# A change to a kernel

A Trainium2 kernel in raw Bass. Each change is traced through the code before it is run; then its result is given, and at the end why.

## The inputs

From the reference program:

~~~python
D_MODEL = 2048
BATCH = 1
SEQ = 256
DEPTH = 1
DEC_BATCH = 8
DEC_SEQ = 8
PAST_LEN = 256
PAGE_SIZE = 128
HEAD_DIM = 128
NSA_HEADS = 8
NSA_KV_HEADS = 2
NSA_GROUP = NSA_HEADS // NSA_KV_HEADS
CMP_LEN = 32
CMP_STRIDE = 16
SEL_BLOCK = 64
SEL_TOP_N = 16
WINDOW = 512
FORCE_BONUS = 1.0e4
MOBA_HEADS = 4
MOBA_BLOCK = 256
MOBA_TOP_K = 3
MEM_HEADS = 4
N_MEM = 256
NSA_Q_BLOCK = 64
MOBA_Q_BLOCK = 32
NSA_WIDTH = NSA_HEADS * HEAD_DIM
NSA_KV_WIDTH = NSA_KV_HEADS * HEAD_DIM
MOBA_WIDTH = MOBA_HEADS * HEAD_DIM
MEM_WIDTH = MEM_HEADS * HEAD_DIM
N_BRANCH = 3
IN_SPLITS = (NSA_WIDTH, 2 * NSA_KV_WIDTH, 2 * NSA_KV_WIDTH, 2 * NSA_KV_WIDTH, 3 * NSA_HEADS, NSA_WIDTH,
             MOBA_WIDTH, 2 * MOBA_WIDTH, MOBA_WIDTH, MEM_WIDTH, MEM_WIDTH, N_BRANCH * D_MODEL)
IN_WIDTH = sum(IN_SPLITS)
RMS_EPS = 1e-6
NEG_INF = -1e30
kernel_name = 'hybrid_nsa_moba_memory_step'
_drawn_inputs = setup_inputs
def setup_inputs(seed: int = 0) -> dict:
    key = jax.random.key(seed)
    ks = jax.random.split(key, 24)
    f32 = jnp.float32
    n_pages = PAST_LEN // PAGE_SIZE
    n_pool = (5 * DEC_BATCH * n_pages + 3) // 4
    win_rows = min(WINDOW, PAST_LEN)
    def nrm(k, shape, scale):
        return jax.random.normal(k, shape, f32) * scale
    page_table = jax.random.permutation(ks[0], n_pool)[:DEC_BATCH * n_pages].reshape(DEC_BATCH, n_pages).astype(jnp.int32)
    return {
        'x_prompt': nrm(ks[1], (BATCH, SEQ, D_MODEL), 1.0),
        'x_sample': nrm(ks[2], (DEC_BATCH, DEC_SEQ, D_MODEL), 1.0),
        'cache_cmp_kv': nrm(ks[3], (DEPTH, n_pool, PAGE_SIZE, 2, NSA_KV_HEADS, HEAD_DIM), 1.0),
        'cache_sel_kv': nrm(ks[4], (DEPTH, n_pool, PAGE_SIZE, 2, NSA_KV_HEADS, HEAD_DIM), 1.0),
        'cache_moba_kv': nrm(ks[5], (DEPTH, n_pool, PAGE_SIZE, 2, MOBA_HEADS, HEAD_DIM), 1.0),
        'cache_win_kv': nrm(ks[6], (DEPTH, DEC_BATCH, win_rows, 2, NSA_KV_HEADS, HEAD_DIM), 1.0),
        'cache_mem_kv': nrm(ks[7], (DEPTH, DEC_BATCH, N_MEM, 2, MEM_HEADS, HEAD_DIM), 1.0),
        'page_table': page_table,
        'mem_prompt': nrm(ks[8], (BATCH, N_MEM, D_MODEL), 1.0),
        'norm_g': 1.0 + nrm(ks[9], (DEPTH, D_MODEL), 0.1),
        'w_in': nrm(ks[10], (DEPTH, D_MODEL, IN_WIDTH), D_MODEL ** -0.5),
        'phi_pos': nrm(ks[11], (DEPTH, 2, CMP_LEN, HEAD_DIM), 0.1),
        'phi_w1': nrm(ks[12], (DEPTH, 2, CMP_LEN, HEAD_DIM, HEAD_DIM), (CMP_LEN * HEAD_DIM) ** -0.5),
        'phi_w2': nrm(ks[13], (DEPTH, 2, HEAD_DIM, HEAD_DIM), HEAD_DIM ** -0.5),
        'mem_norm_g': 1.0 + nrm(ks[14], (DEPTH, D_MODEL), 0.1),
        'w_mem_kv': nrm(ks[15], (DEPTH, D_MODEL, 2 * MEM_WIDTH), D_MODEL ** -0.5),
        'w_br_nsa': nrm(ks[16], (DEPTH, NSA_WIDTH, D_MODEL), NSA_WIDTH ** -0.5),
        'w_br_moba': nrm(ks[17], (DEPTH, MOBA_WIDTH, D_MODEL), MOBA_WIDTH ** -0.5),
        'w_br_mem': nrm(ks[18], (DEPTH, MEM_WIDTH, D_MODEL), MEM_WIDTH ** -0.5),
        'w_out': nrm(ks[19], (DEPTH, D_MODEL, D_MODEL), D_MODEL ** -0.5),
        'final_norm_g': 1.0 + nrm(ks[20], (D_MODEL,), 0.1),
    }
def setup_inputs(seed=0):
    import zlib
    import numpy as np
    out = dict(_drawn_inputs(seed))
    spreads = {}
    factors = {'phi_pos': 5.805}
    for name, (base, spread) in spreads.items():
        noise = np.random.default_rng([zlib.crc32(name.encode()), seed]).standard_normal(out[name].shape)
        drawn = base * np.exp(spread * noise) if base else spread * noise
        out[name] = jnp.asarray(drawn.astype(out[name].dtype))
    for name, factor in factors.items():
        out[name] = (out[name] * factor).astype(out[name].dtype)
    return out
~~~

## The kernel

This version passes the check below. Parts that the changes do not touch are left out, as marked.

~~~python
import numpy as np
import concourse.bass as bass
from concourse import mybir
from contextlib import ExitStack
P = 128
D_MODEL, SEQ, DEC_BATCH, DEC_SEQ, PAST, PAGE = 2048, 256, 8, 8, 256, 128
HD, NSA_H, GROUPS, MOBA_H, MEM_H, N_MEM = 128, 8, 2, 4, 4, 256
REP = NSA_H // GROUPS
CMP_LEN, CMP_STRIDE = 32, 16
N_CMP = SEQ // CMP_STRIDE - 1
EPS = 1e-6
NEG = -1e30
KB = D_MODEL // P
N_SMP = DEC_BATCH * DEC_SEQ
TOK = SEQ + N_SMP
HEADS = NSA_H + MOBA_H + MEM_H
PAGES = PAST // PAGE
KEYS_S = PAST + DEC_SEQ
SEQS = DEC_BATCH + 1
SCALE = HD ** -0.5
W_CMP, W_SEL, W_WIN, W_GN = 1024, 1536, 2048, 2560
W_ZN, W_QB, W_KB, W_ZB, W_QM, W_ZM, W_GM = 2584, 3608, 4120, 5144, 5656, 6168, 6680
# ... lines 23 to 28 stand in the diff
ALU = mybir.AluOpType
ACT = mybir.ActivationFunctionType
AX = mybir.AxisListType.X
class Chain:
    def __init__(self, eng, sem):
        self.eng, self.sem, self.n, self.reg, self.per, self.at = eng, sem, 0, None, 0, 0
    def loop(self, reg, per):
        self.reg, self.per, self.at = reg, per, 0
# ... lines 37 to 39 left out
        self.reg, self.at = None, 0
    def add(self, ins):
        self.at += 1
        ins.then_inc(self.sem, 1)
        return self.n + self.at if self.reg is None else self.reg * self.per + (self.n + self.at)
    def wait(self, mark):
        self.eng.wait_ge(self.sem, mark)
    def link(self, ins):
        self.wait(self.add(ins))
    def settle(self):
        self.n, self.at = self.n + self.at, 0
def build(nc, A):
    ctx = ExitStack()
    with ctx:
        def sem(name):
            return ctx.enter_context(nc.semaphore(name))
        BASE = 16512
        LIMIT = 229344
        ctx.enter_context(nc.sbuf_tensor("arena", [P, (LIMIT - BASE) // 4 - 64], f32))
        top = [BASE]
        def at(name, shape, dt, offset):
            size = 4 * int(np.prod(shape[1:]))
            assert offset % 32 == 0 and offset + size <= LIMIT - 64, (name, offset, size)
            return nc.alloc_sbuf_tensor_at(name, shape, dt, offset=offset)
        def fixed(name, shape, dt=f32):
            t = at(name, shape, dt, top[0])
            top[0] += -(-4 * int(np.prod(shape[1:])) // 32) * 32
            return t
        raw = fixed("raw", [P, 2, KB, P])
        w_hi = fixed("w_hi", [P, 2, KB, P], f32r)
        w_lo = fixed("w_lo", [P, 2, KB, P], f32r)
        h_hi = fixed("h_hi", [P, KB, TOK], f32r)
        h_lo = fixed("h_lo", [P, KB, TOK], f32r)
        ident = fixed("ident", [P, P])
        ones = fixed("ones", [P, P])
        gains = fixed("gains", [P, 3, KB])
# ... lines 76 to 85 left out
        st = fixed("st", [P, 16])
# ... lines 87 to 94 left out
        F = top[0]
        Z_, O_, Q_, K_, V_, G_ = F, F + 20480, F + 40960, F + 61440, F + 81920, F + 94208
        x_t = at("x_t", [P, KB, TOK], f32, Z_)
# ... lines 98 to 111 left out
        inv_m = at("inv_m", [P, N_MEM], f32, G_ + 7168)
        w_gn = at("w_gn", [P, KB, NGP], f32, G_ + 8192)
        fold = at("fold", [P, NGP], f32, G_ + 10240)
        hx = at("hx", [P, 2, 288], f32, G_ + 7168)
        he = at("he", [P, 2, 288], f32, G_ + 9472)
        z_t = at("z_t", [P, HEADS, TOK], f32, Z_)
        o_t = at("o_t", [P, HEADS, TOK], f32, O_)
# ... lines 119 to 126 stand in the diff
        p_x = fixed("p_x", [P, 2, SEQ])
        assert top[0] <= K_ + 4 * 4 * TOK
        top[0] = G_ + 4608
        pt_ab = fixed("pt_ab", [P, 2, 512])
        pt_x = fixed("pt_x", [P, 2, SEQ])
        vc_g = fixed("vc_g", [P, P])
        z_tmp = fixed("z_tmp", [P, TOK])
        p_c = at("p_c", [P, 2, P], f32, Z_ + 15 * 4 * TOK)
        top[0] = K_
# ... lines 136 to 143 left out
        top[0] = V_
# ... lines 145 to 149 left out
        top[0] = G_
# ... lines 151 to 156 left out
        top[0] = G_ + 4608
        vs_new = fixed("vs_new", [P, 8 * P])
        ptb = [fixed(f"ptb{n}", [P, 3, P]) for n in range(2)]
        top[0] = used_up
        oz = fixed("oz", [P, 2, TOK])
        g12 = fixed("g12", [P, 2, 2, TOK])
        assert top[0] <= F
# ... lines 164 to 175 stand in the diff
        vnew_dram = nc.dram_tensor("vnew_scratch", [N_SMP, 8 * P], f32, kind="Internal").ap()
        def two(name):
            return [sem(f"{name}{u}") for u in range(2)]
        raw_ready, hi_ready, lo_ready, mm_done, w_free = [two(n) for n in ("raw_ready", "hi_ready", "lo_ready", "mm_done", "w_free")]
        v_out, g12_rdy = two("v_out"), two("g12_rdy")
        m_in, x_in, raw0_in, raw1_in = [[sem(f"{name}{n}") for n in range(4)] for name in ("m_in", "x_in", "raw0_in", "raw1_in")]
        v_raw_in = [sem(f"v_raw_in{n}") for n in range(4)]
        v_hi_rdy, v_lo_rdy = sem("v_hi_rdy"), sem("v_lo_rdy")
        (gains_in, ones_rdy, wg0_rdy, hi1_rdy, lo1_rdy, x_squared, m_squared, x_summed, m_summed, ss_done, rms_v, rms_r, hi_x, lo_x, hi_m, lo_m, gn_in, gn_rdy, gn_done, gn_copied,
         consts_in, g_turned, g_tanh, g_rows, pages_in, cmp_in, pos_in, own_cmp, hid_x, hid_e, hid_rdy, kc_done,
         kc_rdy, v_turned, v_rows_rdy, kv_out, gate_wr, gate_rd, vnew_wr, win_wr) = [sem(n) for n in (
             "gains_in ones_rdy wg0_rdy hi1_rdy lo1_rdy x_squared m_squared x_summed m_summed ss_done rms_v rms_r hi_x lo_x hi_m lo_m gn_in gn_rdy gn_done gn_copied "
             "consts_in g_turned g_tanh g_rows pages_in cmp_in pos_in own_cmp hid_x hid_e hid_rdy kc_done "
             "kc_rdy v_turned v_rows_rdy kv_out gate_wr gate_rd vnew_wr win_wr").split()]
        (s_ready, vc_rdy, max_rdy, exp_done, p_ready, pt_ready, pt_copied, o_ready, o_copied, z_rdy, z_tanh, z_done, g0_rdy,
         smp_saved, pt_win_copied) = [sem(n) for n in ("s_ready vc_rdy max_rdy exp_done p_ready pt_ready pt_copied o_ready "
                                        "o_copied z_rdy z_tanh z_done g0_rdy smp_saved pt_win_copied").split()]
        (b_staged, kt_in, vs_in, bs_ready, bvc_rdy, bmax_rdy, bexp_done, bp_ready, bpt_ready, bpt_copied, brow_ready,
# ... lines 194 to 205 stand in the diff
            flat = p_x[:].rearrange("p q n -> p (q n)")
            if i >= MOBA_H:
                return p_x[:, q, :]
            return flat[:, P:3 * P] if q else flat[:, 0:P]
        @block.sync
        def _(sp):
            def weight_tile(u, j):
                sp.wait_ge(lo_ready[u], j + 1)
# ... lines 214 to 220 left out
            def memory_rows(n):
                sp.dma_start(m_t[:, 4 * n:4 * n + 4, :], A["m_t"][:, 4 * n:4 * n + 4, :]).then_inc(m_in[n], 16)
            def page_of(b, n):
                return sp.value_load(pages[0:1, b * PAGES + n:b * PAGES + n + 1], min_val=0, max_val=A["n_pool"] - 1)
            def compression_page(b, n):
                page = page_of(b, n)
                for c in range(2):
                    sp.dma_start(cmp_t[:, c, 2 * b:2 * b + 2, n * PAGE:(n + 1) * PAGE],
                                 A["cmp_pages"][bass.ds(page, 1), c, :, :, :].rearrange("a p g r -> p (a g) r")).then_inc(cmp_in, 16)
            for u in range(2):
                sp.sem_inc(raw_ready[u], 16)
            sp.dma_start(gains[:], A["gains"]).then_inc(gains_in, 16)
            for n in range(4):
                sp.dma_start(raw[:, 0, 4 * n:4 * n + 4, :].rearrange("p k c -> p (k c)"),
                             A["stream"][0, :, 4 * n * P:(4 * n + 4) * P]).then_inc(raw0_in[n], 16)
# ... lines 236 to 268 left out
            def load_values(b):
                for n in range(PAGES):
                    page = page_of(b, n)
                    sp.dma_start(vs_sel[:, n, :], A["sel_v"][bass.ds(page, 1)].rearrange("a p c -> p (a c)")).then_inc(vs_in, 16)
                    sp.dma_start(vs_moba[:, n, :], A["moba_v"][bass.ds(page, 1)].rearrange("a p c -> p (a c)")).then_inc(vs_in, 16)
                sp.dma_start(vs_win[:], A["win_v"][b].rearrange("n p c -> p n c")).then_inc(vs_in, 16)
                sp.dma_start(vs_mem[:], A["mem_v"][b].rearrange("n p c -> p n c")).then_inc(vs_in, 16)
                sp.dma_start(vs_new[0:DEC_SEQ, :], vnew_dram[b * DEC_SEQ:(b + 1) * DEC_SEQ, :]).then_inc(vs_in, 16)
            for i in range(NSA_H):
                weight_tile(1, J_Z + i + 1)
                if i == NSA_H - 1:
                    sp.wait_ge(o_ready, NSA_H)
                    sp.wait_ge(vnew_wr, 16)
                    sp.wait_ge(new_zero, 1)
                    load_values(0)
                weight_tile(0, J_Z + i + 2)
                if i == NSA_H - 2:
                    sp.wait_ge(s_ready, 3 * NSA_H)
                    sp.wait_ge(kv_out, 32)
                    sp.wait_ge(smp_saved, 2)
                    load_keys(0)
                if i == NSA_H - 1:
                    sp.wait_ge(bs_ready, 3)
                    load_keys(1)
            for b in range(DEC_BATCH):
                weight_tile(1, J_G0 + b + 1)
                if b + 1 < DEC_BATCH:
                    sp.wait_ge(brow_ready, b + 1)
                    load_values(b + 1)
                weight_tile(0, J_G0 + b + 2)
                if b + 2 < DEC_BATCH:
                    sp.wait_ge(bs_ready, 3 * (b + 2))
# ... lines 301 to 311 stand in the diff
                pool.sem_inc(v_out[u], 16)
            pool.dma_start(w_gn[:], A["w_gn"]).then_inc(gn_in, 16)
            pool.dma_start(fold[:], A["fold"]).then_inc(gn_in, 16)
            pool.wait_ge(mm_done[1], 4)
            pool.dma_start(pages[:], A["page_table"]).then_inc(pages_in, 16)
            for dst, name in ((w_phi2, "phi_w2"), (dist, "dist"), (mask_cmp, "mask_cmp"),
                              (vis_cmp, "vis_cmp"), (slopes, "slopes"), (ident, "ident")):
                pool.dma_start(dst[:], A[name]).then_inc(consts_in, 16)
# ... lines 320 to 332 left out
            for u in range(2):
                pool.wait_ge(mm_done[u], J_MEM + 5)
            pool.dma_start(cmp_t[:, :, 2 * SEQS, :], A["phi_pos"]).then_inc(pos_in, 16)
            for u in range(2):
                pool.wait_ge(w_free[u], J_CMP + 2 + 1)
            pool.dma_start(A["mem_out"][0:4].rearrange("t p c -> p t c"), kv_t[:, 12:16, 0:N_MEM]).then_inc(kv_out, 16)
            pool.dma_start(A["kv_out"][0:12].rearrange("t p c -> p t c"), kv_t[:, 0:12, :]).then_inc(kv_out, 16)
            for u in range(2):
                pool.wait_ge(w_free[u], J_V + 1)
            nc.gpsimd.tensor_copy(q_smp[:].rearrange("p b h t -> p h b t"), q_t[:, :, SEQ:TOK].rearrange("p h (b t) -> p h b t", t=DEC_SEQ)).then_inc(smp_saved, 1)
            nc.gpsimd.tensor_copy(k_smp[:], kv_t[:, 4:12, SEQ:TOK]).then_inc(smp_saved, 1)
# ... lines 344 to 346 left out
            for dst, name in ((bias_nsa, "bias_nsa"), (bias_moba, "bias_moba")):
                pool.dma_start(dst[:], A[name]).then_inc(bias_in, 16)
# ... lines 349 to 351 left out
            for b in range(DEC_BATCH):
# ... lines 353 to 355 left out
                nc.gpsimd.tensor_copy(kt_nsa[:, :, PAST:KEYS_S], k_smp[:, 0:4, cols]).then_inc(b_staged, 1)
                nc.gpsimd.tensor_copy(kt_moba[:, :, PAST:KEYS_S], k_smp[:, 4:8, cols]).then_inc(b_staged, 1)
                nc.gpsimd.tensor_copy(qb_pad[:, :, 0:DEC_SEQ], q_smp[:, b, NSA_H:HEADS, :]).then_inc(b_staged, 1)
                if b == 0:
                    pool.wait_ge(o_ready, NSA_H)
                    nc.gpsimd.memset(vs_new[:], 0.0).then_inc(new_zero, 1)
            for n in range(DEC_BATCH):
                pool.wait_ge(mm_done[1], J_MRG + 2 * n + 2)
# ... lines 364 to 382 stand in the diff
                pool.wait_ge(v_out[u], 16 * 7)
        @block.scalar
        def _(act):
            def split_hi(u, j):
                act.wait_ge(raw_ready[u], j * 16 + 16)
                act.wait_ge(mm_done[u], j + 1)
                nc.scalar.activation(w_hi[:, u], raw[:, u], ACT.Copy).then_inc(hi_ready[u], 1)
            act.sem_inc(v_rows_rdy, 2)
            for n in range(4):
                act.dma_start(x_t[:, 4 * n:4 * n + 2, :], A["x_t"][:, 4 * n:4 * n + 2, :]).then_inc(x_in[n], 16)
            for n in range(4):
                act.dma_start(raw[:, 1, 4 * n:4 * n + 4, :].rearrange("p k c -> p (k c)"),
                              A["stream"][1, :, 4 * n * P:(4 * n + 4) * P]).then_inc(raw1_in[n], 16)
            def high_part(hi, x, gain, n, done):
                for kb in range(4 * n, 4 * n + 4):
                    nc.scalar.activation(hi[:, kb, :], x[:, kb, :], ACT.Identity, scale=gains[:, gain, kb:kb + 1]).then_inc(done, 1)
            def square(sq, x, n, done):
                nc.scalar.activation(sq[:, 4 * n:4 * n + 4], x[:, 4 * n:4 * n + 4], ACT.Square).then_inc(done, 1)
# ... lines 401 to 406 left out
            for n in range(4):
                act.wait_ge(raw1_in[n], 16)
                nc.scalar.activation(w_hi[:, 1, 4 * n:4 * n + 4], raw[:, 1, 4 * n:4 * n + 4], ACT.Copy).then_inc(hi1_rdy, 1)
# ... lines 410 to 496 left out
            def sample_exps(b):
                act.wait_ge(bmax_rdy, b * 3 + 1)
                nc.scalar.activation(pb_nsa[:, 0:KEYS_S], pb_nsa[:, 0:KEYS_S], ACT.Exp, bias=nmx[:, 0:1], accum_out=sums[:, 0:1]).then_inc(bexp_done, 1)
                nc.scalar.activation(pb_nsa[0:64, 288:288 + N_CMP], S0[0:64, 272:272 + N_CMP], ACT.Exp, bias=nmx[0:64, 1:2],
                                     accum_out=sums[0:64, 1:2]).then_inc(bexp_done, 1)
# ... lines 502 to 527 left out
            def gate0_tile(u, b):
                split_hi(u, b + (J_G0 + 1))
                act.wait_ge(w_free[u], b + (J_G0 + 2))
                nc.scalar.activation(g0_t[:, b * 2 + u, :], g0_t[:, b * 2 + u, :], ACT.Tanh, scale=0.5).then_inc(g0_rdy, 1)
            for b in range(DEC_BATCH):
# ... lines 533 to 536 left out
                nc.scalar.activation(o_win[:], OB[:, 64:P], ACT.Copy).then_inc(bo_copied, 1)
                nc.scalar.activation(o_t[:, NSA_H:HEADS, SEQ + b * DEC_SEQ:SEQ + (b + 1) * DEC_SEQ],
                                     OB[:, P:3 * P].rearrange("p (h t) -> p h t", t=32)[:, :, 0:DEC_SEQ], ACT.Copy).then_inc(bo_copied, 1)
                gate0_tile(1, b)
            def oz_high(h0, h1):
                for h in range(h0, h1):
                    act.wait_ge(oz_rdy, h + 1)
                    nc.scalar.activation(oz_hi[:, h, :], oz[:, h % 2, :], ACT.Copy).then_inc(oz_hi_rdy, 1)
            oz_high(0, 4)
            for k in range(KB // 2):
                for br in range(2):
                    for u in range(2):
                        split_hi(u, k * 3 + (J_MRG + br + 1))
                        act.wait_ge(w_free[u], k * 3 + (J_MRG + br + 2))
                        nc.scalar.activation(g12[:, u, br, :], g12[:, u, br, :], ACT.Tanh, scale=0.5).then_inc(g12_rdy[u], 1)
                        if k == 0 and br * 2 + u < 3:
                            oz_high(4 + 4 * (br * 2 + u), 8 + 4 * (br * 2 + u))
                for u in range(2):
# ... lines 555 to 565 stand in the diff
            def split_lo(u, j):
                dve.wait_ge(hi_ready[u], j + 1)
                nc.vector.tensor_tensor(w_lo[:, u], raw[:, u], w_hi[:, u].bitcast(f32), ALU.subtract).then_inc(lo_ready[u], 1)
            for u in range(2):
                dve.sem_inc(lo_ready[u], 1)
                dve.sem_inc(w_free[u], 1)
            dve.sem_inc(hi_ready[0], 1)
            dve.sem_inc(lo_ready[0], 1)
            dve.sem_inc(mrg_lo_rdy, 1)
            nc.vector.memset(ones[:], 1.0).then_inc(ones_rdy, 1)
            def root_input(n, total, v_sem):
                nc.vector.tensor_scalar(rt[:, 0, 0:n], total, 1.0 / D_MODEL, EPS, ALU.mult, ALU.add).then_inc(v_sem, 1)
            def inverse_root(n, out, r_sem, count):
                v, t, y = rt[:, 0, 0:n], rt[:, 1, 0:n], out[:, 0:n]
                dve.wait_ge(r_sem, count)
# ... lines 581 to 585 left out
            def low_part(lo, x, hi, gain, n, ready, done):
                for kb in range(4 * n, 4 * n + 4):
                    dve.wait_ge(ready, kb + 1)
                    nc.vector.scalar_tensor_tensor(lo[:, kb, :], x[:, kb, :], gains[:, gain, kb:kb + 1], hi[:, kb, :].bitcast(f32),
                                                   ALU.mult, ALU.subtract).then_inc(done, 1)
            def key_tile(n, bk, j):
                dve.wait_ge(mm_done[n % 2], j + 2)
                nc.vector.tensor_tensor(kv_t[:, 4 + n, :], bk[:, 0:TOK], inv[:], ALU.mult).then_inc(w_free[n % 2], 1)
# ... lines 594 to 677 left out
            for k in range(2):
                for u in range(2):
# ... lines 680 to 682 left out
                    rows = kv_t[:, 2 * k + u, 0:SEQ].rearrange("p (g n s) -> p g s n", g=PAGES, s=CMP_STRIDE)
# ... lines 684 to 697 left out
            def hidden_in(c):
                bk = (S0, S1)[c]
# ... lines 700 to 817 left out
            def z_gated(u, i):
                slot = z_t[:, i * 2 + u, :]
# ... lines 820 to 864 left out
            def oz_split(h0, h1):
                for h in range(h0, h1, 2):
                    for u in range(2):
                        if h:
                            dve.wait_ge(oz_lo_rdy, h + u - 1)
                        nc.vector.scalar_tensor_tensor(oz[:, u, :], o_t[:, h + u, :], 0.5, z_t[:, h + u, :], ALU.mult,
                                                       ALU.mult).then_inc(oz_rdy, 1)
                    for u in range(2):
                        dve.wait_ge(oz_hi_rdy, h + u + 1)
                        nc.vector.tensor_tensor(oz_lo[:, h + u, :], oz[:, u, :], oz_hi[:, h + u, :].bitcast(f32),
                                                ALU.subtract).then_inc(oz_lo_rdy, 1)
            dve.wait_ge(o_copied, NSA_H)
            dve.wait_ge(bo_copied, 3 * DEC_BATCH)
            oz_split(0, 4)
            for k in range(KB // 2):
                for br in range(2):
                    for u in range(2):
                        dve.wait_ge(mm_done[u], k * 3 + (J_MRG + br + 2))
                        nc.vector.tensor_tensor(g12[:, u, br, :], W[u][:, 0:TOK], inv[:], ALU.mult).then_inc(w_free[u], 1)
# ... lines 884 to 886 left out
                for u in range(2):
                    banks = ((S0, S1, S2), (P0, P1, OB))[u]
                    dve.wait_ge(mm_done[u], k * 3 + (J_MRG + 4))
                    dve.wait_ge(g0_rdy, KB)
                    dve.wait_ge(g12_rdy[u], k * 2 + 2)
                    dve.wait_ge(mrg_lo_rdy, k * 2 + (u + 1))
                    nc.vector.scalar_tensor_tensor(bt[:, 0, :], g0_t[:, k * 2 + u, :], 1.0, banks[0][:, 0:TOK], ALU.add, ALU.mult)
                    ch.link(nc.vector.scalar_tensor_tensor(bt[:, 1, :], g12[:, u, 0, :], 1.0, banks[1][:, 0:TOK], ALU.add, ALU.mult))
                    nc.vector.scalar_tensor_tensor(bt[:, 2, :], g12[:, u, 1, :], 1.0, banks[2][:, 0:TOK], ALU.add,
                                                   ALU.mult).then_inc(w_free[u], 1)
                    ch.link(nc.vector.tensor_tensor(bt[:, 0, :], bt[:, 0, :], bt[:, 1, :], ALU.add))
                    dve.wait_ge(w_free[u], k * 3 + (J_MRG + 4))
# ... lines 899 to 939 stand in the diff
                pe.sem_inc(mm_done[u], 1)
            def part(u, j, hi, lo, n, kbs, out=None, first=0, last=KB - 1, spare=False):
                if kbs[0] == 0:
                    pe.wait_ge(lo_ready[u], j + 2)
                    if not spare:
                        pe.wait_ge(w_free[u], j + 1)
                out = W[u] if out is None else out
                for kb in kbs:
                    nc.tensor.matmul(out[:, 0:n], w_hi[:, u, kb, :], hi[:, kb, :], start=(kb == first), stop=False)
                    nc.tensor.matmul(out[:, 0:n], w_hi[:, u, kb, :], lo[:, kb, :], start=False, stop=False)
                    mm = nc.tensor.matmul(out[:, 0:n], w_lo[:, u, kb, :], hi[:, kb, :], start=False, stop=(kb == last))
                if kbs[-1] == KB - 1:
                    mm.then_inc(mm_done[u], 1)
            ALL, PART_A, PART_B, PART_C = range(KB), range(0, 5), range(5, 10), range(10, KB)
# ... lines 954 to 961 left out
            for kb in range(KB):
                if kb % 4 == 0:
                    pe.wait_ge(x_in[kb // 4], 32)
                    pe.wait_ge(wg0_rdy, kb // 4 + 1)
                mm = nc.tensor.matmul(W[0][:, 0:TOK], raw[:, 0, kb, :], x_t[:, kb, :], start=(kb == 0), stop=(kb == KB - 1))
            mm.then_inc(mm_done[0], 1)
# ... lines 968 to 1053 left out
            def prompt_scores(i):
# ... lines 1055 to 1057 left out
                c0 = N_CMP + P
# ... lines 1059 to 1067 left out
                c1 = P if i < MOBA_H else SEQ
# ... lines 1069 to 1073 left out
            def prompt_turn(i):
# ... lines 1075 to 1087 left out
                else:
                    for kb in range(2):
                        for q in range(2):
                            c0 = P * (kb ^ (1 - q))
# ... lines 1092 to 1115 left out
            def sample_scores(b):
# ... lines 1117 to 1129 left out
                for g in range(GROUPS):
                    h0 = (b * 2 + g) * N_CMP
# ... lines 1132 to 1206 left out
            for k in range(KB // 2):
# ... lines 1208 to 1210 left out
                for u in range(2):
                    banks = ((S0, S1, S2), (P0, P1, OB))[u]
                    j = k * 3 + (J_MRG + 2)
                    for bk, h0, h1 in ((banks[0], 0, 8), (banks[1], 8, 12), (banks[2], 12, 16)):
                        if k == 0 and u == 0:
                            for h in range(h0, h1, 2):
                                pe.wait_ge(oz_lo_rdy, h + 2)
# ... lines 1218 to 1243 stand in the diff
    a = {k: np.asarray(v) for k, v in inputs.items()}
    n_pool = a["cache_sel_kv"].shape[1]
    def tiles(m, c0, n):
        return m[:, c0:c0 + n * P].reshape(KB, P, n, P).transpose(2, 1, 0, 3).reshape(n, P, KB * P)
    w_in = a["w_in"][0]
    w_br = np.concatenate([a["w_br_nsa"][0], a["w_br_moba"][0], a["w_br_mem"][0]], 0)
    sel, win, mob = tiles(w_in, W_SEL, 4), tiles(w_in, W_WIN, 4), tiles(w_in, W_KB, 8)
    g = tiles(w_in, W_GM, 48)
    br = tiles(w_br, 0, KB)
    merge = [x for k in range(KB // 2) for x in (g[16 + 2 * k:18 + 2 * k], g[32 + 2 * k:34 + 2 * k], br[2 * k:2 * k + 2])]
    w_q = np.concatenate([tiles(w_in, 0, 8), tiles(w_in, W_QB, 4), tiles(w_in, W_QM, 4)], 0)
    phi = a["phi_w1"][0].reshape(2, 2, CMP_STRIDE, HD, HD).transpose(0, 1, 3, 2, 4).reshape(4, P, KB * P)
# ... lines 1256 to 1262 stand in the diff
    def keys_t(x):
        return x.transpose(0, 3, 2, 1)
    q, s = np.arange(SEQ)[:, None], np.arange(SEQ)[None, :]
    dist = np.where(s <= q, s - q, NEG).astype(np.float32)
    dist = np.concatenate([dist[:P, P:], dist[:P, :P], dist[P:]], 1)
    ends = np.arange(N_CMP) * CMP_STRIDE + CMP_LEN - 1
    seen = ends[None, :] <= np.arange(SEQ)[:, None]
# ... lines 1270 to 1283 left out
    w_gn = np.zeros((P, KB, NGP), np.float32)
    w_gn[:, :, :NG] = w_in[:, W_GN:W_GN + NG].reshape(KB, P, NG).transpose(1, 0, 2)
    pos = np.zeros((P, 2, PAST), np.float32)
    pos[:, :, :CMP_LEN] = a["phi_pos"][0].transpose(2, 0, 1)
    host = {
        "w_gn": w_gn, "fold": np.tile(np.eye(NGP, dtype=np.float32), (P // NGP, 1)),
        "stream": stream,
# ... lines 1291 to 1296 stand in the diff
        "cmp_pages": cmp_c.transpose(0, 2, 4, 3, 1).reshape(n_pool, 2, HD, GROUPS, PAGE // CMP_STRIDE, CMP_STRIDE
                                                            ).swapaxes(4, 5).reshape(n_pool, 2, HD, GROUPS, PAGE),
        "sel_k": keys_t(sel_c[:, :, 0]), "sel_v": sel_c[:, :, 1].reshape(n_pool, PAGE, -1),
        "moba_k": keys_t(moba_c[:, :, 0]), "moba_v": moba_c[:, :, 1].reshape(n_pool, PAGE, -1),
        "win_k": keys_t(win_c[:, :, 0]), "win_v": win_c[:, :, 1].reshape(DEC_BATCH, 2, P, -1),
        "mem_k": keys_t(mem_c[:, :, 0]), "mem_v": mem_c[:, :, 1].reshape(DEC_BATCH, 2, P, -1),
        "cache_win": win_c.reshape(DEC_BATCH, PAST, -1),
# ... lines 1304 to 1310 stand in the diff
        arrays["in_" + name] = np.ascontiguousarray(v)
        A[name] = nc.dram_tensor("in_" + name, v.shape, mybir.dt.from_np(v.dtype), kind="ExternalInput").ap()
    for name, shape in out_shapes.items():
# ... lines 1314 to 1320 stand in the diff
        both = np.stack([kv[:, ks], kv[:, vs]], 1)
        return both[:SEQ][None, None], both[SEQ:].reshape(1, DEC_BATCH, DEC_SEQ, 2, -1, HD)
    cmp_p, cmp_s = pick([0, 1], [2, 3])
    sel_p, sel_s = pick([4, 5], [12, 13])
    win_p, win_s = pick([6, 7], [14, 15])
    mob_p, mob_s = pick([8, 9, 10, 11], [16, 17, 18, 19])
    win_all = np.concatenate([res["out_win_old"].reshape(1, DEC_BATCH, PAST, 2, GROUPS, HD), win_s], 2)
# ... lines 1328 to 1330 left out
    return tuple(np.ascontiguousarray(v) for v in out)
~~~

## The check

Each version is built for the chip and then run in the instruction-level simulator with its race detector on. The run must end, and the outputs must be finite and agree with the reference within bounds. A version can fail by a data race, a semaphore race, a deadlock, NaN or inf, wrong values, a read of memory that it has not written, or a refusal by the build. The simulator fills memory that was never written with NaN and refuses most reads of bytes that still belong to an earlier tile.

## Change 1, to the kernel above

~~~diff
--- before.py
+++ after.py
@@ -23,6 +23,7 @@
 NG = 3 * NSA_H
 J_K, J_MEM, J_CMP, J_Q, J_PHI, J_V, J_Z, J_G0, J_MRG, J_OUT, J_END = 0, 4, 8, 10, 16, 20, 24, 32, 40, 64, 72
 NGP = 32
+OC = 512
 f32 = mybir.dt.float32
 f32r = mybir.dt.float32r
 i32 = mybir.dt.int32
@@ -119,8 +120,8 @@
         g0_t = at("g0_t", [P, KB, TOK], f32, Q_)
         oz_hi = at("oz_hi", [P, HEADS, TOK], f32r, Z_)
         oz_lo = at("oz_lo", [P, HEADS, TOK], f32r, O_)
-        mrg_hi = at("mrg_hi", [P, KB, TOK], f32r, K_)
-        mrg_lo = at("mrg_lo", [P, KB, TOK], f32r, K_ + 20480)
+        mrg = at("mrg", [P, KB, 2 * TOK], f32r, K_)
+        mrg_hi = mrg[:, :, 0:TOK]
         top[0] = K_
         p_sel = fixed("p_sel", [P, 384])
         p_win = fixed("p_win", [P, 384])
@@ -164,12 +165,13 @@
         top[0] = K_ + 40960
         bt = fixed("bt", [P, 3, TOK])
         top[0] = Z_
-        y_t = fixed("y_t", [P, KB, TOK])
-        y_out = fixed("y_out", [P, KB, TOK])
-        y_sq = fixed("y_sq", [P, 2, TOK])
-        y_ss = fixed("y_ss", [P, TOK])
-        y_last = fixed("y_last", [P, TOK])
-        y_diag = fixed("y_diag", [P, 3, P])
+        y_t = fixed("y_t", [P, 3, D_MODEL])
+        y_out = fixed("y_out", [P, 3, D_MODEL])
+        y_gain = fixed("y_gain", [P, D_MODEL])
+        y_sq = fixed("y_sq", [P, OC])
+        y_ss = fixed("y_ss", [P, 4, 3])
+        y_v3, y_m, y_f, y_tmp = [fixed(name, [P, 3]) for name in ("y_v3", "y_m", "y_f", "y_tmp")]
+        assert top[0] <= K_
         bank = [ctx.enter_context(nc.psum_tensor(f"bank{n}", [P, 512], f32)) for n in range(8)]
         W, (S0, S1, S2, P0, P1, OB) = bank[:2], bank[2:]
         gate_dram = nc.dram_tensor("gate_scratch", [N_SMP, NG], f32, kind="Internal").ap()
@@ -194,12 +196,15 @@
          brow_copied, bo_ready, bo_copied, pad_zero, new_zero, pc_zero, pb_zero, bias_in) = [
             sem(n) for n in ("b_staged kt_in vs_in bs_ready bvc_rdy bmax_rdy bexp_done bp_ready bpt_ready bpt_copied "
                              "brow_ready brow_copied bo_ready bo_copied pad_zero new_zero pc_zero pb_zero bias_in").split()]
-        (oz_rdy, oz_hi_rdy, oz_lo_rdy, mrg_rdy, mrg_hi_rdy, mrg_lo_rdy, y_in, y_sums, y_squared, y_ssd, y_v, y_r, y_turned, y_inv, y_rdy, y_wr) = [
-            sem(n) for n in ("oz_rdy oz_hi_rdy oz_lo_rdy mrg_rdy mrg_hi_rdy mrg_lo_rdy y_in y_sums y_squared y_ssd y_v y_r "
-                             "y_turned y_inv y_rdy y_wr").split()]
+        (oz_rdy, oz_hi_rdy, oz_lo_rdy, mrg_rdy, mrg_hi_rdy, mrg_lo_rdy, y_in, y_done, y_put, y_zero, y_squared, y_v, y_r, y_fac, y_gained, y_rdy, y_rdy_act, y_wr) = [
+            sem(n) for n in ("oz_rdy oz_hi_rdy oz_lo_rdy mrg_rdy mrg_hi_rdy mrg_lo_rdy y_in y_done y_put y_zero y_squared y_v y_r "
+                             "y_fac y_gained y_rdy y_rdy_act y_wr").split()]
         dve_chain = sem("dve_chain")
         carrier = sem("carrier")
         block = ctx.enter_context(nc.Block())
+        out_sets = ((W[0], W[1], S0), (S2, P0, P1))
+        rows_of = (N_SMP, P, P)
+        halves = (slice(0, N_SMP), slice(N_SMP, P))
         def one(t, idx, n=TOK, first=0):
             return t[:, bass.ds(idx, 1), first:first + n].rearrange("p a c -> p (a c)")
         def cross_rows(i, q):
@@ -301,11 +306,20 @@
                     load_keys(b + 2)
             weight_tile(1, J_MRG + 1)
             weight_tiles(J_MRG + 2, J_END)
-            for n in range(8):
-                sp.wait_ge(y_rdy, 2 * (n + 1))
-                sp.dma_start(A["y_out"][2 * n:2 * n + 2].rearrange("t p c -> p t c"),
-                             y_out[:, 2 * n:2 * n + 2, :]).then_inc(y_wr, 16)
-            sp.wait_ge(y_wr, 128)
+            half = D_MODEL // 2
+            sp.wait_ge(y_rdy, 1)
+            sp.dma_start(A["y_out"][0:P, 0:half], y_out[:, 1, 0:half]).then_inc(y_wr, 16)
+            sp.wait_ge(y_rdy_act, 1)
+            sp.dma_start(A["y_out"][SEQ:TOK], y_out[0:N_SMP, 0, :]).then_inc(y_wr, 16)
+            sp.wait_ge(y_rdy, 2)
+            sp.dma_start(A["y_out"][0:P, half:], y_out[:, 1, half:]).then_inc(y_wr, 16)
+            sp.wait_ge(y_rdy_act, 2)
+            sp.dma_start(A["y_out"][P:SEQ, 0:half], y_out[:, 2, 0:half]).then_inc(y_wr, 16)
+            for n in range(2):
+                sp.wait_ge(y_rdy, 3 + n)
+                sp.dma_start(A["y_out"][P:SEQ, half + n * OC:half + (n + 1) * OC],
+                             y_out[:, 2, half + n * OC:half + (n + 1) * OC]).then_inc(y_wr, 16)
+            sp.wait_ge(y_wr, 6 * 16)
         @block.gpsimd
         def _(pool):
             for u in range(2):
@@ -364,19 +378,10 @@
                 pool.dma_start(A["win_old"][n], A["cache_win"][n]).then_inc(win_wr, 16)
             for u in range(2):
                 pool.wait_ge(mm_done[u], J_OUT + 1)
-            pool.dma_start(y_t[:], A["x_t"]).then_inc(y_in, 16)
-            pool.wait_ge(mrg_rdy, KB)
-            nc.gpsimd.memset(y_ss[:], 0.0).then_inc(y_sums, 1)
-            with pool.Fori(0, KB // 2 - 1) as k:
-                for u in range(2):
-                    pool.wait_ge(w_free[u], k + (J_OUT + 2))
-                    nc.gpsimd.tensor_tensor(y_sq[:, u, :], one(y_t, k * 2 + u), one(y_t, k * 2 + u), ALU.mult).then_inc(y_sums, 1)
-                    pool.wait_ge(y_sums, k * 4 + (2 * u + 2))
-                    nc.gpsimd.tensor_tensor(y_ss[:], y_ss[:], y_sq[:, u, :], ALU.add).then_inc(y_sums, 1)
-            pool.wait_ge(w_free[0], J_END + 1)
-            nc.gpsimd.tensor_tensor(y_sq[:, 0, :], y_t[:, KB - 2, :], y_t[:, KB - 2, :], ALU.mult).then_inc(y_sums, 1)
-            pool.wait_ge(y_sums, 2 * KB - 2)
-            nc.gpsimd.tensor_tensor(y_ss[:], y_ss[:], y_sq[:, 0, :], ALU.add).then_inc(y_sums, 1)
+            pool.dma_start(y_t[:, 1:3, :], A["x_rows"][0:SEQ].rearrange("(n p) c -> p n c", p=P)).then_inc(y_in, 16)
+            pool.dma_start(y_t[0:N_SMP, 0, :], A["x_rows"][SEQ:TOK]).then_inc(y_in, 16)
+            pool.dma_start(y_gain[:], A["gain_rows"]).then_inc(y_in, 16)
+            nc.gpsimd.memset(y_ss[:], 0.0).then_inc(y_zero, 1)
             pool.wait_ge(win_wr, 16 * DEC_BATCH)
             pool.wait_ge(kv_out, 32)
             for u in range(2):
@@ -555,11 +560,30 @@
                     split_hi(u, k * 3 + (J_MRG + 3))
                     act.wait_ge(mrg_rdy, k * 2 + u + 1)
                     nc.scalar.activation(mrg_hi[:, k * 2 + u, :], bt[:, 0, :], ACT.Copy).then_inc(mrg_hi_rdy, 1)
-            with act.Fori(0, KB // 2 - 1) as k:
-                for u in range(2):
-                    split_hi(u, k + (J_OUT + 1))
-            act.wait_ge(y_v, 1)
-            nc.scalar.activation(st[:, 3:6], st[:, 0:3], ACT.Sqrt).then_inc(y_r, 1)
+            def squared(g, n):
+                r = slice(0, rows_of[n])
+                act.wait_ge(y_put, 3 * g + n + 1)
+                nc.scalar.activation(y_sq[r, :], y_t[r, n, g * OC:(g + 1) * OC], ACT.Square,
+                                     accum_out=y_ss[r, g, n:n + 1]).then_inc(y_squared, 1)
+            def root(n0, n1, count):
+                act.wait_ge(y_v, count)
+                nc.scalar.activation(y_f[:, n0:n1], y_m[:, n0:n1], ACT.Sqrt).then_inc(y_r, 1)
+            def scaled(n, rows, c0, c1, count):
+                act.wait_ge(y_fac, count)
+                nc.scalar.activation(y_out[0:rows, n, c0:c1], y_out[0:rows, n, c0:c1], ACT.Copy, scale=y_f[0:rows, n:n + 1]).then_inc(y_rdy_act, 1)
+            act.wait_ge(y_zero, 1)
+            for t in range(2, KB):
+                split_hi(t % 2, J_OUT + t // 2)
+                if t >= 5 and t % 4 == 1:
+                    for n in range(3):
+                        squared(t // 4 - 1, n)
+            squared(3, 0)
+            squared(3, 1)
+            root(0, 2, 1)
+            act.wait_ge(y_gained, 11)
+            scaled(0, N_SMP, 0, D_MODEL, 1)
+            root(2, 3, 2)
+            scaled(2, P, 0, D_MODEL // 2, 2)
         @block.vector
         def _(dve):
             ch = Chain(dve, dve_chain)
@@ -899,41 +923,76 @@
                     nc.vector.tensor_tensor(bt[:, 0, :], bt[:, 0, :], bt[:, 2, :], ALU.add).then_inc(mrg_rdy, 1)
                     split_lo(u, k * 3 + (J_MRG + 3))
                     dve.wait_ge(mrg_hi_rdy, k * 2 + (u + 1))
-                    nc.vector.tensor_tensor(mrg_lo[:, k * 2 + u, :], bt[:, 0, :], mrg_hi[:, k * 2 + u, :].bitcast(f32),
+                    nc.vector.tensor_tensor(mrg[:, k * 2 + u, TOK:TOK + N_SMP], bt[:, 0, SEQ:TOK],
+                                            mrg[:, k * 2 + u, SEQ:TOK].bitcast(f32), ALU.subtract)
+                    nc.vector.tensor_tensor(mrg[:, k * 2 + u, TOK + N_SMP:], bt[:, 0, 0:SEQ], mrg[:, k * 2 + u, 0:SEQ].bitcast(f32),
                                             ALU.subtract).then_inc(mrg_lo_rdy, 1)
-            def out_block(u, k):
-                dve.wait_ge(mm_done[u], k + (J_OUT + 2))
-                nc.vector.scalar_tensor_tensor(one(y_t, k * 2 + u), W[u][:, 0:TOK], 0.5, one(y_t, k * 2 + u), ALU.mult,
-                                               ALU.add).then_inc(w_free[u], 1)
-            split_lo(0, J_OUT + 1)
-            dve.wait_ge(y_in, 16)
-            out_block(0, 0)
-            out_block(1, 0)
-            split_lo(1, J_OUT + 1)
-            with dve.Fori(1, KB // 2 - 1) as k:
-                for u in range(2):
-                    out_block(u, k)
-                    split_lo(u, k + (J_OUT + 1))
-            for u in range(2):
-                dve.wait_ge(mm_done[u], J_END + 1)
-                nc.vector.scalar_tensor_tensor(y_t[:, KB - 2 + u, :], W[u][:, 0:TOK], 0.5, y_t[:, KB - 2 + u, :], ALU.mult,
-                                               ALU.add).then_inc(w_free[u], 1)
-            dve.wait_ge(w_free[1], J_END + 1)
-            nc.vector.tensor_tensor(y_last[:], y_t[:, KB - 1, :], y_t[:, KB - 1, :], ALU.mult).then_inc(y_squared, 1)
-            v, y, t = st[:, 0:3], st[:, 3:6], st[:, 6:9]
-            dve.wait_ge(y_ssd, 1)
-            nc.vector.tensor_scalar(v, S0[:, 0:3], 1.0 / D_MODEL, EPS, ALU.mult, ALU.add).then_inc(y_v, 1)
+            def out_sample(g):
+                bk = out_sets[g % 2][0]
+                slot = y_t[0:N_SMP, 0, g * OC:(g + 1) * OC]
+                dve.wait_ge(y_done, 2 * g + 1)
+                ch.link(nc.vector.scalar_tensor_tensor(slot, bk[halves[0], :], 0.5, slot, ALU.mult, ALU.add))
+                nc.vector.scalar_tensor_tensor(slot, bk[halves[1], :], 0.5, slot, ALU.mult, ALU.add).then_inc(y_put, 1)
+            def out_prompt(g, n):
+                slot = y_t[:, n, g * OC:(g + 1) * OC]
+                if n == 1:
+                    dve.wait_ge(y_done, 2 * g + 2)
+                else:
+                    dve.wait_ge(mm_done[1], J_OUT + 2 * g + 3)
+                nc.vector.scalar_tensor_tensor(slot, out_sets[g % 2][n][:], 0.5, slot, ALU.mult, ALU.add).then_inc(y_put, 1)
+            def gained_rows(g, n):
+                r, c = slice(0, rows_of[n]), slice(g * OC, (g + 1) * OC)
+                dve.wait_ge(y_put, 3 * g + n + 1)
+                nc.vector.tensor_tensor(y_out[r, n, c], y_t[r, n, c], y_gain[r, c], ALU.mult).then_inc(y_gained, 1)
+            def mean(n0, n1):
+                nc.vector.scalar_tensor_tensor(y_m[:, n0:n1], y_ss[:, 3, n0:n1], 1.0 / D_MODEL, y_v3[:, n0:n1], ALU.mult, ALU.add).then_inc(y_v, 1)
+            def newton(n0, n1):
+                v, y, t = y_m[:, n0:n1], y_f[:, n0:n1], y_tmp[:, n0:n1]
+                ch.link(nc.vector.reciprocal(y, y))
+                ch.link(nc.vector.scalar_tensor_tensor(t, y, -0.5, y, ALU.mult, ALU.mult))
+                ch.link(nc.vector.tensor_tensor(t, t, v, ALU.mult))
+                nc.vector.scalar_tensor_tensor(y, t, 1.5, y, ALU.add, ALU.mult).then_inc(y_fac, 1)
+            def scaled(n, c0, c1):
+                nc.vector.tensor_scalar_mul(y_out[:, n, c0:c1], y_out[:, n, c0:c1], y_f[:, n:n + 1]).then_inc(y_rdy, 1)
+            for t in range(2, KB):
+                if t >= 5 and t % 4 == 1:
+                    g = t // 4 - 1
+                    if g == 0:
+                        dve.wait_ge(y_in, 48)
+                    out_sample(g)
+                    out_prompt(g, 1)
+                    out_prompt(g, 2)
+                split_lo(t % 2, J_OUT + t // 2)
+                if t >= 5 and t % 4 == 1:
+                    for n in range(3):
+                        gained_rows(g, n)
+            dve.wait_ge(y_squared, 9)
+            ch.link(nc.vector.tensor_tensor(y_v3[:], y_ss[:, 0, :], y_ss[:, 1, :], ALU.add))
+            ch.link(nc.vector.tensor_tensor(y_v3[:], y_v3[:], y_ss[:, 2, :], ALU.add))
+            ch.link(nc.vector.tensor_scalar(y_v3[:], y_v3[:], 1.0 / D_MODEL, EPS, ALU.mult, ALU.add))
+            out_sample(3)
+            gained_rows(3, 0)
+            out_prompt(3, 1)
+            gained_rows(3, 1)
+            dve.wait_ge(y_squared, 11)
+            mean(0, 2)
             dve.wait_ge(y_r, 1)
-            ch.link(nc.vector.reciprocal(y, y))
-            ch.link(nc.vector.scalar_tensor_tensor(t, y, -0.5, y, ALU.mult, ALU.mult))
-            ch.link(nc.vector.tensor_tensor(t, t, v, ALU.mult))
-            ch.link(nc.vector.scalar_tensor_tensor(y, t, 1.5, y, ALU.add, ALU.mult))
-            for n in range(3):
-                nc.vector.tensor_scalar_mul(y_diag[:, n, :], ident[:], st[:, 3 + n:4 + n]).then_inc(y_turned, 1)
-            dve.wait_ge(y_inv, 1)
-            for kb in range(KB):
-                nc.vector.scalar_tensor_tensor(y_out[:, kb, :], y_t[:, kb, :], gains[:, 2, kb:kb + 1], S1[:, 0:TOK],
-                                               ALU.mult, ALU.mult).then_inc(y_rdy, 1)
+            newton(0, 2)
+            dve.wait_ge(y_fac, 1)
+            dve.wait_ge(y_gained, 11)
+            scaled(1, 0, D_MODEL // 2)
+            out_prompt(3, 2)
+            last = slice(3 * OC, D_MODEL)
+            dve.wait_ge(y_put, 12)
+            ch.link(nc.vector.tensor_tensor_reduce(out=y_out[:, 2, last], in0=y_t[:, 2, last], in1=y_t[:, 2, last], scale=1.0, scalar=0.0,
+                                                   op0=ALU.mult, op1=ALU.add, accum_out=y_ss[:, 3, 2:3]))
+            mean(2, 3)
+            scaled(1, D_MODEL // 2, D_MODEL)
+            dve.wait_ge(y_r, 2)
+            newton(2, 3)
+            dve.wait_ge(y_fac, 2)
+            scaled(2, D_MODEL // 2, 3 * OC)
+            nc.vector.scalar_tensor_tensor(y_out[:, 2, last], y_t[:, 2, last], y_f[:, 2:3], y_gain[:, last], ALU.mult, ALU.mult).then_inc(y_rdy, 1)
         @block.tensor
         def _(pe):
             for u in range(2):
@@ -1218,26 +1277,38 @@
                                 part(u, j, oz_hi, oz_lo, TOK, range(h, h + 2), bk, h0, h1 - 1)
                         else:
                             part(u, j, oz_hi, oz_lo, TOK, range(h0, h1), bk, h0, h1 - 1)
-            pe.wait_ge(mrg_lo_rdy, KB)
-            part(0, J_OUT, mrg_hi, mrg_lo, TOK, range(0, KB - 1))
-            pe.wait_ge(mrg_lo_rdy, KB + 1)
-            part(0, J_OUT, mrg_hi, mrg_lo, TOK, range(KB - 1, KB))
-            part(1, J_OUT, mrg_hi, mrg_lo, TOK, ALL)
-            with pe.Fori(1, KB // 2) as k:
-                for u in range(2):
-                    part(u, k + J_OUT, mrg_hi, mrg_lo, TOK, ALL)
-            firsts = (0, P, TOK - P)
-            pe.wait_ge(y_sums, 2 * KB - 1)
-            for n, first in enumerate(firsts):
-                nc.tensor.matmul(S0[:, n:n + 1], y_ss[:, first:first + P], ones[:, 0:1], start=(n == 0), stop=False, skip_group_check=True)
-            pe.wait_ge(y_squared, 1)
-            for n, first in enumerate(firsts):
-                mm = nc.tensor.matmul(S0[:, n:n + 1], y_last[:, first:first + P], ones[:, 0:1], start=False, stop=True, skip_group_check=True)
-            mm.then_inc(y_ssd, 1)
-            for n, (c0, c1) in enumerate(((0, P), (P, SEQ), (SEQ, TOK))):
-                pe.wait_ge(y_turned, n + 1)
-                mm = nc.tensor.matmul(S1[:, c0:c1], ones[:], y_diag[:, n, P - (c1 - c0):P], start=True, stop=True)
-            mm.then_inc(y_inv, 1)
+            def out_tile(t):
+                u, g, q = t % 2, t // 4, t % 4
+                sample, *prompt = out_sets[g % 2]
+                pe.wait_ge(lo_ready[u], J_OUT + t // 2 + 2)
+                if t == 0:
+                    pe.wait_ge(w_free[0], J_OUT + 1)
+                    pe.wait_ge(w_free[1], J_OUT)
+                if t == 4:
+                    pe.wait_ge(w_free[1], J_OUT + 1)
+                if g >= 2 and q == 0:
+                    pe.wait_ge(y_put, 3 * (g - 1))
+                if g == 0:
+                    pe.wait_ge(mrg_lo_rdy, 4 * q + 5)
+                high, low = [[w[:, u, 4 * i:4 * i + 4, :].rearrange("p k c -> p (k c)") for i in range(4)] for w in (w_hi, w_lo)]
+                for i in range(4):
+                    kb = 4 * q + i
+                    both = mrg[:, kb, SEQ:TOK + N_SMP]
+                    nc.tensor.matmul(sample[:], both, high[i], start=(kb == 0), stop=False)
+                    mm = nc.tensor.matmul(sample[:], both, low[i], start=False, stop=(kb == KB - 1))
+                if q == 3:
+                    mm.then_inc(y_done, 1)
+                for n in range(2):
+                    for i in range(4):
+                        kb, h0, l0 = 4 * q + i, n * P, TOK + N_SMP + n * P
+                        nc.tensor.matmul(prompt[n][:], mrg[:, kb, h0:h0 + P], high[i], start=(kb == 0), stop=False)
+                        nc.tensor.matmul(prompt[n][:], mrg[:, kb, l0:l0 + P], high[i], start=False, stop=False)
+                        mm = nc.tensor.matmul(prompt[n][:], mrg[:, kb, h0:h0 + P], low[i], start=False, stop=(kb == KB - 1))
+                    if n == 0 and q == 3:
+                        mm.then_inc(y_done, 1)
+                mm.then_inc(mm_done[u], 1)
+            for t in range(KB):
+                out_tile(t)
 def kernel(**inputs):
     import concourse.bacc as bacc
     from concourse.bass_utils import run_bass_kernel_spmd
@@ -1256,7 +1327,8 @@
     stream = np.concatenate([
         sel[:2], win[:2], mob[:4], tiles(a["w_mem_kv"][0], 0, 8), tiles(w_in, W_CMP, 4), w_q[:12],
         np.stack([w_q[12:], phi], 1).reshape(8, P, KB * P), sel[2:], win[2:], mob[4:],
-        tiles(w_in, W_ZN, 8), tiles(w_in, W_ZB, 4), tiles(w_in, W_ZM, 4), g[:16], *merge, tiles(a["w_out"][0], 0, KB)], 0)
+        tiles(w_in, W_ZN, 8), tiles(w_in, W_ZB, 4), tiles(w_in, W_ZM, 4), g[:16], *merge,
+        a["w_out"][0].reshape(4, 4, P, 4, OC).transpose(3, 0, 2, 1, 4).reshape(KB, P, KB * P)], 0)
     assert stream.shape[0] == 2 * J_END
     def blocks_t(x):
         return x.reshape(-1, KB, P).transpose(2, 1, 0)
@@ -1291,6 +1363,7 @@
         "x_t": blocks_t(x),
         "m_t": blocks_t(a["mem_prompt"].reshape(N_MEM, D_MODEL)),
         "gains": np.stack([a["norm_g"][0], a["mem_norm_g"][0], a["final_norm_g"]]).reshape(3, KB, P).transpose(2, 0, 1),
+        "x_rows": x, "gain_rows": np.tile(a["final_norm_g"][None, :], (P, 1)),
         "page_table": a["page_table"].reshape(1, -1),
         "phi_w2": a["phi_w2"][0].transpose(1, 0, 2),
         "phi_pos": pos.reshape(P, 2, PAGES, PAGE // CMP_STRIDE, CMP_STRIDE).swapaxes(3, 4).reshape(P, 2, PAST),
@@ -1304,7 +1377,7 @@
         "dist": dist, "mask_cmp": mask_cmp, "vis_cmp": vis, "slopes": slopes,
         "bias_nsa": bias_nsa, "bias_moba": bias_moba.reshape(P, KEYS_S), "ident": np.eye(P, dtype=np.float32),
     }
-    out_shapes = {"y_out": (KB, P, TOK), "kv_out": (20, P, TOK), "mem_out": (8, P, N_MEM), "win_old": (DEC_BATCH, PAST, 4 * HD)}
+    out_shapes = {"y_out": (TOK, D_MODEL), "kv_out": (20, P, TOK), "mem_out": (8, P, N_MEM), "win_old": (DEC_BATCH, PAST, 4 * HD)}
     nc = bacc.Bacc("TRN2", target_bir_lowering=False, num_devices=1)
     A, arrays = {"n_pool": n_pool}, {}
     for name, v in host.items():
@@ -1314,7 +1387,7 @@
         A[name] = nc.dram_tensor("out_" + name, shape, f32, kind="ExternalOutput").ap()
     build(nc, A)
     res = run_bass_kernel_spmd(nc, [arrays], core_ids=[0]).results[0]
-    y = res["out_y_out"].reshape(D_MODEL, TOK).T
+    y = res["out_y_out"]
     kv = res["out_kv_out"].transpose(2, 0, 1)
     mem = res["out_mem_out"].transpose(2, 0, 1)
     def pick(ks, vs):
~~~

### Trace

1. The hunks, in order.
 - `OC = 512` is new.
 - `mrg_hi`/`mrg_lo` become one `mrg` [P, KB, 640] at K_, with `mrg_hi` its columns 0:320.
 - The output buffers at Z_ become row-major `y_t`, `y_out`, `y_gain`, `y_sq`, `y_ss` and four small tiles.
 - Semaphores are renamed or added; `out_sets`, `rows_of` and `halves` are new.
 - Sync stores six row pieces.
 - Pool loads `y_t`, `y_gain` and clears `y_ss`; its square-and-sum loop goes.
 - ACT does squares, roots and scales. DVE does copies out, gain and Newton.
 - PE runs `out_tile` with activations stationary, on W0, W1, S0 and S2, P0, P1.
 - The host re-tiles `w_out` and adds `x_rows` and `gain_rows`.

2. Layout of `mrg`. Columns 0:256 hold prompt hi, 256:320 sample hi, 320:384 sample lo, 384:640 prompt lo. `mrg[:, kb, SEQ:TOK + N_SMP]` is 256:384, so 128 stationary columns: 64 hi rows above 64 lo rows. Against `high` and `low` this gives both halves of the sample product, and `out_sample` adds partitions 0:64 and 64:128. Prompt uses `h0 = n*P` and `l0 = 384 + n*P`, which matches. Size is 16*640*4 = 40960 bytes, ending where `bt` starts at K_+40960.

3. Host tiles. `reshape(4, 4, P, 4, OC).transpose(3, 0, 2, 1, 4)` gives (g, q, p, i, c), tile 4g+q, with row (4q+i)*128+p. PE uses `kb = 4 * q + i` and flattens four 128-column blocks per i. These agree.

4. Counts between engines. Merge trip k=7 brings `w_free[u]` to 7*3+40+4 = 65 = J_OUT+1 and `mm_done[u]` to 65. Tile 0 waits `w_free[0]` 65 (S0 drained, W0 drained) and `w_free[1]` 64 (W1 read by the last `g12`). Tile 4 waits `w_free[1]` 65, covering P0 and P1; S2 is covered by `w_free[0]`. Tiles 8 and 12 wait `y_put` 3 and 6, the drains of groups 0 and 1. `mrg_lo_rdy` starts at 1, so block kb is ready at kb+2; q=3 needs 17 = 4*3+5. All banks are ordered.

5. Could the engines block each other? Tile t=2: `split_hi(0, 65)` waits `mm_done[0]` 66, which tile 0 gives. At t=5 DVE waits `y_done` 1, from tile 3, whose weights were split at t=3. Trip t=9 needs tile 7, split already. t=13 needs tile 11. At the end ACT squares (3,0) and (3,1) after `y_put` 10 and 11; DVE waits `y_squared` 11, then `y_r` 1, and ACT's `root` waits `y_v` 1, raised before. `y_gained` reaches 9+2 = 11. No cycle appears.

6. Are `out_prompt` waits right? For n=2, `mm_done[1]` must reach J_OUT+2g+3. Tile 4g+3 is job J_OUT+2g+1 on u=1, and a job j leaves `mm_done` at j+2. Correct. The stores wait six times 16, which equals the six transfers.

7. The Z_ region in bytes: `y_t` 0 to 24576, `y_out` to 49152, `y_gain` to 57344, `y_sq` to 59392, `y_ss` 48 bytes from 59392, then four 32-byte slots to 59584. K_ is Z_+61440, so the assert holds. The earlier owners are `oz_hi` (0 to 20480), `oz_lo` (20480 to 40960) and `g0_t` at Q_ = Z_+40960, 16 blocks of 1280 bytes. Who still uses these when the new writers arrive?

8. Pool's three loads follow `pool.wait_ge(mm_done[u], J_OUT + 1)` for both u. That shows every merge matmul done, so `oz_hi` and `oz_lo` are free. `y_gain` covers `g0_t` offsets 8192 to 16384, blocks 6 to 12. Block 12 is read by DVE at k=6, u=0, before that trip's `w_free[0]` increment to 62; the k=7 first matmul on u=0 waits `w_free[0]` 62. Reaching `mm_done[0]` 65 therefore implies that read is over. The loads are safe.

9. `y_ss` is at `g0_t` offset 59392-40960 = 18432. 18432/1280 = 14.4, so it lies in block 14, bytes 512 to 560, elements 128 to 139. Block 14 is read at k=7, u=0 by `scalar_tensor_tensor(bt[:, 0, :], g0_t[:, k * 2 + u, :], 1.0, banks[0][:, 0:TOK], ...)`, and this read itself comes after `dve.wait_ge(mm_done[u], k * 3 + (J_MRG + 4))`, that is `mm_done[0]` 65. Pool's `nc.gpsimd.memset(y_ss[:], 0.0)` also follows only 65 on both. The removed line `pool.wait_ge(mrg_rdy, KB)` stood ahead of the old memset and put it after all merge reads.

10. Does `mm_done[1]` 65 order the read some other way? The u=1 branch job is j=63. In `part` it waits `lo_ready[1]` 65 and `w_free[1]` 64. `w_free[1]` 64 comes from `g12` br=1, u=1 of k=7, which precedes the u=0 combination on DVE. The `lo_ready[1]` value for job 63 comes from a split in the br loop (lines 884 to 886 left out); the next `split_lo(1, 64)` is printed and gives the value beyond it. So the u=1 matmuls need nothing from the u=0 combination. DVE may still be waiting for `g12_rdy[0]` 16 from ACT while both counts stand at 65.

11. Could Pool's own queue hold the memset back? The three `dma_start` calls just issue; the memset has no wait on `y_in`. By the Trainium skill's architecture page, engines run in parallel and are ordered only by semaphores. Nothing here joins Pool to the DVE read.

12. `y_sq` also overlaps blocks 12 to 14, but ACT writes it after `y_put` 1, which DVE raises after all merges. `y_v3` and its neighbours, in block 14 too, are written by DVE and ACT later in the same order. Only the memset is exposed. ACT's accumulations wait `y_zero`, so the later use of `y_ss` is ordered.

13. Operand rules: `out_sample` reads PSUM partitions 64:128 with an SBUF operand at 0, one PSUM tensor input, output in SBUF. The Trainium skill's hang condition concerns two SBUF inputs in different quadrants, which is not the case.

14. Weighing: the arithmetic, banks and counts close. One unordered pair stays open, Pool's memset of `y_ss` against DVE's read of `g0_t` block 14, left by the loss of the `mrg_rdy` wait. It needs no rare schedule to be unordered. The forecast is that the race detector reports it; if the memset won, part of the merged prompt would be wrong as well.

Verdict before the run: it fails with a data race (chance of passing: 6 in 100).

### Result

The version failed with a data race.

~~~text
RaceCondition: Single-core race (core 0)
WRITE(y_ss_135) without proper synchronization with prior op READ(g0_t_97) which is DVE instruction #834, but this WRITE is only synchronized with DVE instructions through #833.
Prior Instruction I-4172 : DVE TensorScalarPtr wait:S[mrg_lo_rdy]>=15 out=[dt.float32@bt_130_set:[[960, 128], [1, 320]]] in=[dt.float32@g0_t_97_set+4480:[[5120, 128], [1, 320]], 1, dt.float32@bank2_set:[[512, 128], [1, 320]]] op0=AluOpType.add reverse0=False op1=AluOpType.mult reverse1=False apply_transpose=False is_tensor_scalar_addr=False is_scalar_tensor_tensor=True is_tensor_tensor_scan=False negate_second_output=False 
Current Instruction I-1484 :  PL Memset out=[dt.float32@y_ss_135_set:[[12, 128], [1, 12]]] mode=Const constant=0  update:S[y_zero]++1
Prior Instruction Traceback:
  File 
~~~

## Trying a fix

Step 9 found it: Pool's `y_ss` memset (I-1484) is unordered with DVE #834, the read of `g0_t` at +4480, block 14, whose `mrg_lo_rdy` wait of 15 marks k=7, u=0. The repair must restore `mrg_rdy` at `KB` before the memset; the loads need none.

~~~diff
--- before.py
+++ after.py
@@ -382,4 +382,5 @@
             pool.dma_start(y_t[0:N_SMP, 0, :], A["x_rows"][SEQ:TOK]).then_inc(y_in, 16)
             pool.dma_start(y_gain[:], A["gain_rows"]).then_inc(y_in, 16)
+            pool.wait_ge(mrg_rdy, KB)
             nc.gpsimd.memset(y_ss[:], 0.0).then_inc(y_zero, 1)
             pool.wait_ge(win_wr, 16 * DEC_BATCH)
~~~

`mrg_rdy` reaches 16 only after the last merge sum on DVE, which follows every combination that reads `g0_t`, so the memset is ordered. No merge work waits for `y_zero`: ACT waits for it only after its merge loop, so no cycle appears, and the three loads still issue first. The remaining risk is a second fault in the new output stage, such as an unordered pair among the small tiles, that the first report hid. The counts there close, so passing is likely. Chance of passing: 86 in 100.

The patched version failed with a data race.

~~~text
RaceCondition: Single-core race (core 0)
WRITE(y_sq_134) without proper synchronization with prior op WRITE(y_sq_134) which is Activation instruction #454, but this WRITE is only synchronized with Activation instructions through #452.
Prior Instruction I-2493 : ACT Activation wait:S[y_put]>=1 out=[dt.float32@y_sq_134_set:[[512, 64], [1, 512]], dt.float32@y_ss_135_set:[[12, 64], [1, 1]]] in=[dt.float32@y_t_131_set:[[6144, 64], [1, 512]], 0, 1, 0] func=ActivationFunctionType.Square  update:S[y_squared]++1
Current Instruction I-2495 : ACT Activation wait:S[y_put]>=2 out=[dt.float32@y_sq_134_set:[[512, 128], [1, 512]], dt.float32@y_ss_135_set+1:[[12, 128], [1, 1]]] in=[dt.float32@y_t_131_set+2048:[[6144, 128], [1, 512]], 0, 1, 0] func=ActivationFunctionType.Square  update:S[y_squared]++1
~~~

### A second try, on top of the first

The first fault is gone: the message no longer names `g0_t`, and the race it hid now shows. It lies between two writes of `y_sq` on ACT. I-2493 is `squared(0, 0)`, with `y_put` 1 and 64 partitions; I-2495 is `squared(0, 1)`, with `y_put` 2 and 128 partitions. Every `squared` call writes the one tile `y_sq` [P, OC], but waits only for DVE's `y_put`. DVE raises `y_put` without waiting for `y_squared`, so the second write is synchronized through ACT #452, while the first is #454. Trace step 12 ordered `y_sq` only against `g0_t`. Each call must wait until the preceding square has completed. That square raises `y_squared` to `3 * g + n`. A wait inside `squared` covers all eleven calls, and there is little room for more tiles below K_.

~~~diff
--- before.py
+++ after.py
@@ -565,4 +565,6 @@
                 r = slice(0, rows_of[n])
                 act.wait_ge(y_put, 3 * g + n + 1)
+                if g + n:
+                    act.wait_ge(y_squared, 3 * g + n)
                 nc.scalar.activation(y_sq[r, :], y_t[r, n, g * OC:(g + 1) * OC], ACT.Square,
                                      accum_out=y_ss[r, g, n:n + 1]).then_inc(y_squared, 1)
~~~

Only ACT raises `y_squared`, once per square, in the order (g, n), so `3 * g + n` is exactly the number of earlier squares and each wait is met by work already issued. The last calls wait for 9 and 10, so no deadlock arises. Apart from those of `out_prompt`, which follow `y_in` 48, the DVE updates that rewrite a tile in the tail are linked or wait for `y_fac`, `y_r` or `y_gained`. A further hidden race or a numeric slip remains possible, but no other printed pair stands open. Chance of passing: 84 in 100.

The patched version passed the check.

The pass confirms both waits together; the second hunk was never run alone, and the patched version was not run on a chip. The first cures the fault. The second orders squares of `y_sq`, which nothing reads, so it only quiets the check. "DVE raises `y_put` without waiting for `y_squared`" is false for `y_put` 10 to 12: DVE has waited for 9 or 11. "All eleven calls": the first takes no wait. "Each call must wait until the preceding square has completed" is too strong for `squared(1, 0)`, `squared(2, 0)` and `squared(3, 0)`. DVE raises `y_put` 4 and 7 after waiting for `hi_ready` of a later split on ACT, and `y_put` 10 after waiting for `y_squared` 9, so those three were already ordered. The seven calls with `n` above 0 were not.

## Why change 1 failed

The check's rule decides both faults. In the Trainium skill too, engines run in parallel and only semaphores order them, so a wait for the event that releases a read says nothing of the read's end. Before the change, `pool.wait_ge(mrg_rdy, KB)` stood ahead of Pool's memset.

The first hazard is real on a chip. The 48 matmuls of job 63 on u=1 lie between the read's release and Pool's, so the read likely finishes first there (not run).

The second fault: for the check, two writes of the same bytes of a tile on ACT or DVE need an explicit drain between them or a wait on a count that is raised by the earlier write or by something ordered after it. Within a group, `y_put` shows only that the input is ready. The old squares on Pool alternated two `y_sq` slots and waited for `y_sums` between steps. On a chip no result hangs on this order, as nothing reads `y_sq`.

The trace in hindsight. Steps 9 to 11 reached the real cause of the first fault: overlap in block 14, the lost `mrg_rdy` wait, nothing joining Pool to the read. The message confirms the pair.

Step 10 is false in "DVE may still be waiting for `g12_rdy[0]` 16 from ACT while both counts stand at 65". ACT issues that tanh before `split_hi(1, 63)`, whose weights job 63 needs, so on ScalarE's strict FIFO `g12_rdy[0]` is 16 before `mm_done[1]` is 65. The read is unordered merely because no increment after it reaches Pool. Step 10 also leaned on the left-out lines 884 to 886 for the split; the first message bears its conclusion out.

Steps 12 and 14 are false where they call the memset the only exposed write. The run of the first try reported two squares of group 0 that both write `y_sq`, a pair that the trace never examined: it compared `y_sq` with other owners of the bytes and not with itself.

The pass of the patched version bears on the deadlock and operand checks of steps 5 and 13 in the build and the simulator only.

To carry over. When a change removes a wait or moves a buffer onto bytes that another engine reads, compute which block it overlaps and check that a remaining wait is reached only after that block's last read, not merely after the event that lets the read start. Then check each new scratch tile against its own previous write, even on one engine.
